# A change to a kernel

A Trainium2 kernel in raw Bass. Each change is traced through the code before it is run; then its result is given, and at the end why.

## The inputs

From the reference program:

~~~python
D_MODEL = 1024
BATCH = 1
SEQ = 256
DEPTH = 1
HEAD_DIM = 64
DIL_GROUPS = ((128, 1), (512, 4), (2048, 16))
N_DIL_GROUPS = 3
DIL_HEADS = 4
MOBA_HEADS = 8
MOBA_BLOCK = 256
MOBA_TOPK = 3
MOBA_Q_CHUNK = 16
N_SELF_HEADS = N_DIL_GROUPS * DIL_HEADS + MOBA_HEADS
REL_BUCKETS = 32
REL_MAX_DIST = 2048
N_MEM = 256
CROSS_HEADS = 4
CROSS_HEAD_DIM = 128
PEER_HEADS = 8
PEER_N_KEYS = 128
PEER_N_EXPERTS = PEER_N_KEYS * PEER_N_KEYS
PEER_KEY_DIM = 256
PEER_TOPK = 16
PEER_TOKEN_CHUNK = 128
RMS_EPS = 1e-6
NEG_INF = -1e30
DIL_WIDTH = N_DIL_GROUPS * 3 * DIL_HEADS * HEAD_DIM
MOBA_WIDTH = 3 * MOBA_HEADS * HEAD_DIM
GATE_WIDTH = 2 * D_MODEL
IN_COLS = DIL_WIDTH + MOBA_WIDTH + GATE_WIDTH
kernel_name = 'hybrid_dilated_moba_peer_layer'
_drawn_inputs = setup_inputs
def setup_inputs(seed: int = 0) -> dict:
    key = jax.random.key(seed)
    ks = jax.random.split(key, 20)
    f32 = jnp.float32
    D = D_MODEL
    def nrm(k, shape, scale):
        return jax.random.normal(k, shape, f32) * scale
    def gain(k, shape):
        return 1.0 + 0.05 * jax.random.normal(k, shape, f32)
    wa = DIL_HEADS * HEAD_DIM
    wb = MOBA_HEADS * HEAD_DIM
    wc = CROSS_HEADS * CROSS_HEAD_DIM
    return {
        'x': nrm(ks[0], (BATCH, SEQ, D), 1.0),
        'mem': nrm(ks[1], (BATCH, N_MEM, D), 1.0),
        'rel_bias': nrm(ks[2], (REL_BUCKETS, N_SELF_HEADS), 0.5),
        'g_mix': gain(ks[3], (DEPTH, D)),
        'w_in': nrm(ks[4], (DEPTH, D, IN_COLS), D ** -0.5),
        'b_gate': nrm(ks[5], (DEPTH, GATE_WIDTH), 0.02),
        'w_branch_a': nrm(ks[6], (DEPTH, wa, D), wa ** -0.5),
        'w_branch_b': nrm(ks[7], (DEPTH, wb, D), wb ** -0.5),
        'w_out': nrm(ks[8], (DEPTH, D, D), D ** -0.5),
        'g_cross': gain(ks[9], (DEPTH, D)),
        'g_mem': gain(ks[10], (DEPTH, D)),
        'w_q_cross': nrm(ks[11], (DEPTH, D, wc), D ** -0.5),
        'w_kv_cross': nrm(ks[12], (DEPTH, D, 2 * wc), D ** -0.5),
        'w_o_cross': nrm(ks[13], (DEPTH, wc, D), wc ** -0.5),
        'g_ffn': gain(ks[14], (DEPTH, D)),
        'w_q_peer': nrm(ks[15], (DEPTH, D, PEER_HEADS * PEER_KEY_DIM), D ** -0.5),
        'peer_sub_keys': nrm(ks[16], (DEPTH, 2, PEER_N_KEYS, PEER_KEY_DIM // 2), (PEER_KEY_DIM // 2) ** -0.5),
        'peer_u': nrm(ks[17], (DEPTH, PEER_N_EXPERTS, D), D ** -0.5),
        'peer_v': nrm(ks[18], (DEPTH, PEER_N_EXPERTS, D), 0.5),
        'g_final': gain(ks[19], (D,)),
    }
def setup_inputs(seed=0):
    import zlib
    import numpy as np
    out = dict(_drawn_inputs(seed))
    spreads = {}
    factors = {'b_gate': 5.849, 'g_cross': 2.932}
    for name, (base, spread) in spreads.items():
        noise = np.random.default_rng([zlib.crc32(name.encode()), seed]).standard_normal(out[name].shape)
        drawn = base * np.exp(spread * noise) if base else spread * noise
        out[name] = jnp.asarray(drawn.astype(out[name].dtype))
    for name, factor in factors.items():
        out[name] = (out[name] * factor).astype(out[name].dtype)
    return out
~~~

## The kernel

This version passes the check below. Parts that the changes do not touch are left out, as marked.

~~~python
from contextlib import ExitStack
import numpy as np
import concourse.bass as bass
from concourse import mybir
ALU = mybir.AluOpType
ACT = mybir.ActivationFunctionType
AX = mybir.AxisListType
F32 = mybir.dt.float32
F32R = mybir.dt.float32r
U32 = mybir.dt.uint32
P = 128
D = 1024
S = 256
TILES = S // P
CHUNKS = D // P
# ... lines 16 to 18 left out
SELF_HEADS = DIL_HEADS * DIL_GROUPS + MOBA_HEADS
SOFTMAXES = DIL_HEADS + MOBA_HEADS
CROSS_HEADS, CROSS_DIM = 4, 128
PEER_HEADS, PEER_KEYS, TOPK = 8, 128, 16
# ... lines 23 to 27 left out
PAIRS = sum(n * w for _, n, w in PAIR_ROWS)
PANEL = 2048
PANELS = ([f"qkv{j}" for j in range(15)] + [f"gate{j}" for j in range(8)]
          + ["branch_a", "branch_b0", "branch_b1", "kv0", "kv1"] + [f"out{j}" for j in range(4)] + ["kv2", "kv3"]
          + [f"qcross{j}" for j in range(2)] + [f"ocross{j}" for j in range(2)]
          + [f"qpeer{j}" for j in range(PEER_HEADS)])
RAW_RING = 2
SPLIT_RING = 3
RING = 8
GROUP = 2
# ... lines 38 to 43 stand in the diff
        return [g * DIL_HEADS + r for g in range(DIL_GROUPS)]
    return [DIL_HEADS * DIL_GROUPS + r - DIL_HEADS]
def self_slots(r):
# ... lines 47 to 52 stand in the diff
        order.append((name, engine))
    for c in range(4):
        add(f"turn_mix{c}", "both")
    add("line", "dve")
    add("keys", "act")
    for j in range(15):
        add(f"qkv{j}", "act")
# ... lines 60 to 78 stand in the diff
        add(f"out{j}", "dve")
    add("kv2", "act")
    add("kv3", "act")
    for c in range(4):
        add(f"turn_cross{c}", "both")
    for j in range(2):
        add(f"qcross{j}", "act")
    for h in range(CROSS_HEADS):
        add(f"cross_score{h}", "act")
    for h in range(CROSS_HEADS + 1):
        if h < CROSS_HEADS:
# ... lines 90 to 97 stand in the diff
    for h in range(PEER_HEADS + 1):
        if h < PEER_HEADS:
            add(f"qpeer{h}", "act")
        if h >= 1:
            add(f"key_score{h - 1}", "act")
    return order
PRODUCTS = product_order()
PLACE = {name: n for n, (name, _) in enumerate(PRODUCTS)}
TAKER = {name: "dve" if e == "both" else e for name, e in PRODUCTS}
def taken_count(name):
    return sum(1 for other, _ in PRODUCTS[:PLACE[name] + 1] if TAKER[other] == TAKER[name])
def high_count(name):
    return sum(1 for _, e in PRODUCTS[:PLACE[name] + 1] if e == "both")
def last_product_of_panel(panel):
    return {"branch_a": "branchA3", "branch_b0": "branchB1", "branch_b1": "branchB3",
            "ocross0": "ocross0_1", "ocross1": "ocross1_1"}.get(panel, panel)
def build(nc, x_in, mem_in, rel_bias, panels, keys_in, experts, gain_cols, gain_rows, ident_in,
          onehot_in, mask_in, iota_in, out):
    with ExitStack() as ctx:
        def sb(name, shape, dt=F32):
            return ctx.enter_context(nc.sbuf_tensor(name, shape, dt))
        def sem(name):
            return ctx.enter_context(nc.semaphore(name))
        line_dram = nc.dram_tensor("line_scratch", [P, SELF_HEADS, LINE_PAD], F32)
        x = sb("x", [P, TILES, D])
        raw = sb("raw", [P, RAW_RING, PANEL])
        w_hi = sb("w_hi", [P, SPLIT_RING, PANEL], F32R)
        w_lo = sb("w_lo", [P, SPLIT_RING, PANEL], F32R)
        h_hi = sb("h_hi", [P, CHUNKS, S], F32R)
        h_lo = sb("h_lo", [P, CHUNKS, S], F32R)
        o_hi = sb("o_hi", [P, CHUNKS, S], F32R)
        o_lo = sb("o_lo", [P, CHUNKS, S], F32R)
        ident = sb("ident", [P, P])
        gains = sb("gains", [P, 48])
        half_b = sb("half_b", [P, 16])
        iota = sb("iota", [P, PAIRS])
        keysT = sb("keysT", [P, 2, PEER_KEYS])
        qpT = sb("qpT", [P, 2, 2, S])
        work = sb("work", [P, TOPK * PAIRS])
        neg_max = sb("neg_max", [P, SOFTMAXES, TILES])
        row_max = sb("row_max", [P, SOFTMAXES, TILES])
        row_sum = sb("row_sum", [P, SOFTMAXES, TILES])
# ... lines 140 to 143 left out
        c_inv = sb("c_inv", [P, CROSS_HEADS, TILES])
        sumsq = sb("sumsq", [P, 5, TILES])
# ... lines 146 to 151 stand in the diff
        ranked_i = sb("ranked_i", [P, 2, TOPK], U32)
        pairs = sb("pairs", [P, 2, PAIRS])
# ... lines 154 to 163 left out
        gate = sb("gate", [P, TOPK])
# ... lines 165 to 179 left out
        bias = part(7680, SELF_HEADS, S)
        probs = part(12800, SELF_HEADS, 384)
        gates = part(0, 2 * CHUNKS, S)
        probsT = part(7680, 8, 384)
        mix_xn = part(16896, TILES, D)
# ... lines 185 to 189 left out
        mem_rows = part(20480, TILES, D)
        qcT = part(0, CROSS_HEADS, S)
        c_probs = part(1024, CROSS_HEADS, TILES * S)
        c_probsT = part(3072, 2, TILES * S)
        cross_xn = part(5120, TILES, D)
# ... lines 195 to 201 stand in the diff
        h_rows = part(20480, TILES, D)
        g_ffn_row = part(11264, D)
# ... lines 204 to 209 stand in the diff
        panel_in = [sem(f"panel_in{i}") for i in range(RAW_RING)]
        w_hi_ready = sem("w_hi_ready")
        w_lo_ready = sem("w_lo_ready")
# ... lines 213 to 217 left out
        product_ready = sem("product_ready")
        taken = {"act": sem("taken_act"), "dve": sem("taken_dve")}
        sumsq_ready = sem("sumsq_ready")
# ... lines 221 to 224 left out
        half_b_ready = sem("half_b_ready")
# ... lines 226 to 232 left out
        merged_sum = sem("merged_sum")
        merged_hi = sem("merged_hi")
        merged_ready = sem("merged_ready")
# ... lines 236 to 252 left out
        out_done = sem("out_done")
        def bank(name):
# ... lines 255 to 261 stand in the diff
        block = ctx.enter_context(nc.Block())
        @block.sync
        def _(sp):
            def load_panel(n):
                if n >= RAW_RING:
                    sp.wait_ge(w_lo_ready, n - RAW_RING + 1)
# ... lines 268 to 283 stand in the diff
                load_panel(n)
                if name == "qkv4":
                    sp.wait_ge(taken["dve"], taken_count("line"))
                    sp.dma_start(line_dram.ap().rearrange("q h c -> h q c"),
                                 line[0:SELF_HEADS].unsqueeze(1).to_broadcast([SELF_HEADS, P, LINE_PAD])
                                 ).then_inc(line_out, 16)
                if name == "qkv7":
                    sp.wait_ge(line_out, 16)
                    sp.dma_start(bias, bass.AP(line_dram, P - 1, [[SELF_HEADS * LINE_PAD - 1, P],
# ... lines 293 to 299 stand in the diff
            for t in range(TILES):
                sp.wait_ge(final_ready, t + 1)
                sp.dma_start(out[0, t * P:(t + 1) * P, :], x[:, t, :]).then_inc(out_done, 16)
            sp.wait_ge(out_done, 16 * TILES)
        @block.tensor
        def _(pe):
            def begin(name):
                n = PLACE[name]
                if n >= BANKS:
                    before = PRODUCTS[n - BANKS][0]
                    pe.wait_ge(taken[TAKER[before]], taken_count(before))
                return bank(name)
            def panel(name):
                n = PANELS.index(name)
                pe.wait_ge(w_lo_ready, n + 1)
                return w_hi[:, n % SPLIT_RING, :], w_lo[:, n % SPLIT_RING, :]
# ... lines 316 to 321 left out
            def turn(stage, xn):
                pe.wait_ge(xn_ready, NORM[stage] + 1)
                for c in range(4):
                    b = begin(f"turn_{stage}{c}")
                    for k in range(2):
                        for t in range(TILES):
                            mm = pe.transpose(b[:, k * S + t * P:k * S + (t + 1) * P],
                                              xn[:, t, (2 * c + k) * P:(2 * c + k + 1) * P], ident[:])
                    mm.then_inc(product_ready, 1)
            def channels_by_tokens(name, acts_t):
                w = panel(name)
                b = begin(name)
                for blk in range(2):
                    for k in range(CHUNKS):
                        at = k * S + blk * P
                        mm = split_product(b[:, blk * S:(blk + 1) * S], cut(w, slice(None), slice(at, at + P)),
                                           cut(acts_t, slice(None), k, slice(None)), k == 0, k == CHUNKS - 1)
                mm.then_inc(product_ready, 1)
            def tokens_by_channels(name, acts_t):
                w = panel(name)
                b = begin(name)
                for t in range(TILES):
                    for k in range(CHUNKS):
                        mm = split_product(b[:, t * S:(t + 1) * S],
                                           cut(acts_t, slice(None), k, slice(t * P, (t + 1) * P)),
                                           cut(w, slice(None), slice(k * S, (k + 1) * S)), k == 0, k == CHUNKS - 1)
                mm.then_inc(product_ready, 1)
            def all_taken(name):
                for e in ("act", "dve"):
                    count = sum(1 for other, _ in PRODUCTS[:PLACE[name] + 1] if TAKER[other] == e)
                    if count:
# ... lines 353 to 360 stand in the diff
                      start=True, stop=True).then_inc(product_ready, 1)
            b = begin("keys")
            for p in range(2):
                mm = pe.transpose(b[:, p * P:(p + 1) * P], keys_rows[:, p, :], ident[:])
            mm.then_inc(product_ready, 1)
            all_taken("turn_mix3")
            for j in range(15):
                if j in VALUE_PANELS:
                    tokens_by_channels(f"qkv{j}", h)
                else:
                    channels_by_tokens(f"qkv{j}", h)
            all_taken("qkv14")
            for r in range(SOFTMAXES):
                for s, head in zip(self_slots(r), self_softmax_heads(r)):
                    b = begin(f"score{s}")
                    lo = HEAD_DIM * (head % 2)
                    q = qT[lo:lo + HEAD_DIM, head // 2, :]
# ... lines 378 to 385 stand in the diff
                    for s in self_slots(r):
                        b = begin(f"probs_t{s}")
# ... lines 388 to 393 stand in the diff
                    lo = HEAD_DIM * ((r - 1) % 2)
                    heads = self_softmax_heads(r - 1)
                    for i, head in enumerate(heads):
                        pt = probsT[:, self_slots(r - 1)[i] % 8, :]
                        v = vv[:, :, head * HEAD_DIM:(head + 1) * HEAD_DIM]
                        pe.matmul(b[lo:lo + HEAD_DIM, 0:S], v[:, 0, :], pt[:, 0:S], start=(i == 0), stop=False)
# ... lines 400 to 405 stand in the diff
                    w = panel("branch_a" if branch == "A" else f"branch_b{c // 2}")
                    width = PANEL // chunks
                    b = begin(f"branch{branch}{c}")
                    for i in range(2):
                        col = (2 * c + i) * P % width
                        for k in range(chunks):
                            at = k * width + col
                            mm = split_product(b[:, i * S:(i + 1) * S], cut(w, slice(None), slice(at, at + P)),
# ... lines 414 to 428 stand in the diff
                channels_by_tokens(f"qcross{j}", h)
            all_taken("qcross1")
            for n in range(CROSS_HEADS):
# ... lines 432 to 435 left out
                mm.then_inc(product_ready, 1)
            for n in range(CROSS_HEADS + 1):
                if n < CROSS_HEADS:
                    b = begin(f"cross_probs_t{n}")
                    pe.wait_ge(c_probs_ready, n + 1)
                    for m in range(TILES):
                        for t in range(TILES):
                            mm = pe.transpose(b[:, m * S + t * P:m * S + (t + 1) * P],
                                              c_probs[:, n, t * S + m * P:t * S + (m + 1) * P], ident[:])
                    mm.then_inc(product_ready, 1)
                if n >= 1:
                    b = begin(f"cross_o{n - 1}")
                    all_taken(f"cross_probs_t{n - 1}")
                    for m in range(TILES):
                        mm = pe.matmul(b[:, 0:S], cV[:, m, (n - 1) * P:n * P],
                                       c_probsT[:, (n - 1) % 2, m * S:(m + 1) * S],
# ... lines 452 to 460 stand in the diff
                                           cut(w, slice(None), slice(k * 512, (k + 1) * 512)),
                                           k == 0, k == CROSS_HEADS - 1)
                    mm.then_inc(product_ready, 1)
            turn("ffn", ffn_xn)
            all_taken("turn_ffn3")
            def use_group(u, t, g):
                pe.wait_ge(diag_ready, u * (TOPK // GROUP) + (g + 1))
                for s in range(g * GROUP, (g + 1) * GROUP):
                    for half in range(2):
                        at = D + half * 512
                        mm = pe.matmul(y[:, t, half * 512:(half + 1) * 512], diag[:, s % DIAGS, :],
                                       ring[:, s % RING, at:at + 512], start=False, stop=False,
                                       skip_group_check=True)
                    mm.then_inc(slot_free, 1)
            for n in range(PEER_HEADS + 1):
# ... lines 476 to 484 left out
                if n >= 1:
                    b = begin(f"key_score{n - 1}")
                    all_taken(f"qpeer{n - 1}")
                    for t in range(TILES):
                        for p in range(2):
                            mm = pe.matmul(b[:, (2 * t + p) * P:(2 * t + p + 1) * P],
                                           qpT[:, (n - 1) % 2, p, t * P:(t + 1) * P], keysT[:, p, :],
                                           start=True, stop=True)
                    mm.then_inc(product_ready, 1)
                for g in FIRST_UNIT[n]:
                    use_group(0, 0, g)
            with pe.Fori(1, PEER_HEADS) as u:
                for g in range(TOPK // GROUP):
                    use_group(u, 0, g)
            with pe.Fori(PEER_HEADS, UNITS) as u:
                for g in range(TOPK // GROUP):
                    use_group(u, 1, g)
# ... lines 502 to 515 stand in the diff
            def took(instruction):
                instruction.then_inc(taken["act"], 1)
            def squares(stage, rows):
                n = NORM[stage]
                for t in range(TILES):
                    if stage == "mix":
                        act.wait_ge(x_loaded[t], 16)
                    nc.scalar.activation(y[:, t, :], rows[:, t, :], ACT.Square,
                                         accum_out=sumsq[:, n, t:t + 1]).then_inc(sumsq_ready, 1)
            def roots(stage):
# ... lines 526 to 531 stand in the diff
                    for k in range(2):
                        i = nc.scalar.activation(dst[:, 2 * c + k, :], b[:, k * S:(k + 1) * S], ACT.Copy,
                                                 scale=gains[:, gain + 2 * c + k:gain + 2 * c + k + 1])
# ... lines 535 to 552 stand in the diff
                for t in range(TILES):
                    pr = probs[:, s0:s0 + n, t * P:t * P + (t + 1) * P]
# ... lines 555 to 587 stand in the diff
            squares("cross", x)
            roots("cross")
            for j in range(2, 4):
                pace(f"kv{j}")
                b = take(f"kv{j}")
                took(copy_kv(nc.scalar.copy, j, b, ckT, cV))
            turned("cross", h_hi, 2 * CHUNKS)
            for j in range(2):
                pace(f"qcross{j}")
                b = take(f"qcross{j}")
                took(nc.scalar.copy(qcT[:, 2 * j:2 * j + 2, :].rearrange("p a b -> p (a b)"), b))
            for h in range(CROSS_HEADS):
                b = take(f"cross_score{h}")
                act.wait_ge(c_neg_ready, h + 1)
                for t in range(TILES):
                    i = nc.scalar.activation(c_probs[:, h, t * S:(t + 1) * S], b[:, t * S:(t + 1) * S], ACT.Exp,
# ... lines 604 to 616 stand in the diff
                act.wait_ge(top_ready, n)
                nc.scalar.activation(top_exp[:], top[:], ACT.Exp, bias=neg_top[:, 0:1],
                                     accum_out=top_sum[:, 0:1]).then_inc(top_exp_ready, 1)
# ... lines 620 to 623 left out
            by_unit = scores.rearrange("p (t h k) -> p t h k", t=TILES, h=PEER_HEADS)
            for h in range(PEER_HEADS + 1):
                if h < PEER_HEADS:
                    pace(f"qpeer{h}")
                    b = take(f"qpeer{h}")
# ... lines 629 to 642 left out
            def final_squares(t):
                nc.scalar.activation(x[:, t, :], y[:, t, :], ACT.Square,
                                     accum_out=sumsq[:, NORM["final"], t:t + 1]).then_inc(sumsq_ready, 1)
                act.wait_ge(meansq_ready, NORM["final"] + t + 1)
                nc.scalar.activation(root[:, NORM["final"], t:t + 1], meansq[:, NORM["final"], t:t + 1],
                                     ACT.Sqrt).then_inc(root_ready, 1)
            act.wait_ge(slot_free, RING + PEER_HEADS * TOPK)
# ... lines 650 to 655 left out
        def _(dve):
            def take(name):
                dve.wait_ge(product_ready, PLACE[name] + 1)
                return bank(name)
# ... lines 660 to 673 stand in the diff
                nc.vector.tensor_scalar(meansq[:, n, :], sumsq[:, n, :], 1.0 / D, EPS, ALU.mult, ALU.add
                                        ).then_inc(meansq_ready, 1)
# ... lines 676 to 678 left out
            def normalise(stage, rows, xn):
                inverse_roots(stage)
                for t in range(TILES):
                    i = nc.vector.tensor_scalar(xn[:, t, :], rows[:, t, :], rstd[:, NORM[stage], t:t + 1], None,
                                                ALU.mult)
                i.then_inc(xn_ready, 1)
            def turned(stage, hi, lo, gain):
                for c in range(4):
                    b = take(f"turn_{stage}{c}")
                    dve.wait_ge(high_ready, high_count(f"turn_{stage}{c}"))
                    for k in range(2):
                        n = 2 * c + k
                        i = nc.vector.scalar_tensor_tensor(lo[:, n, :], b[:, k * S:(k + 1) * S],
                                                           gains[:, gain + n:gain + n + 1],
# ... lines 693 to 707 stand in the diff
                dve.wait_ge(row_inv_ready, r + 1)
                s0, n = self_slots(r)[0], len(self_slots(r))
                for t in range(TILES):
                    pr = probs[:, s0:s0 + n, t * P:t * P + (t + 1) * P]
                    i = nc.vector.tensor_scalar(pr, pr, row_inv[:, r, t:t + 1], None, ALU.mult)
                i.then_inc(probs_ready, 1)
            dve.wait_ge(bias_in, 16)
            for r in range(SOFTMAXES):
                s0, n = self_slots(r)[0], len(self_slots(r))
                for s, head in zip(self_slots(r), self_softmax_heads(r)):
                    b = take(f"score{s}")
                    nc.vector.scalar_tensor_tensor(probs[:, s, 0:P], b[:, 0:P], HEAD_DIM ** -0.5,
                                                   bias[:, head, P:S], ALU.mult, ALU.add)
                    took(nc.vector.scalar_tensor_tensor(probs[:, s, P:3 * P], b[:, P:3 * P], HEAD_DIM ** -0.5,
                                                        bias[:, head, :], ALU.mult, ALU.add))
                dve.wait_ge(taken["dve"], taken_count(f"score{s}"))
# ... lines 724 to 726 left out
                i.then_inc(row_max_ready, 1)
# ... lines 728 to 774 stand in the diff
                pace(f"out{j}")
                b = take(f"out{j}")
                xs = x[:, :, j * S:(j + 1) * S]
                took(nc.vector.tensor_tensor(xs, xs, b.rearrange("p (t c) -> p t c", t=TILES), ALU.add))
            normalise("cross", x, cross_xn)
            pace("kv2")
            pace("kv3")
            turned("cross", h_hi, h_lo, 2 * CHUNKS)
            pace("qcross0")
            pace("qcross1")
            for h in range(CROSS_HEADS):
                b = take(f"cross_score{h}")
# ... lines 787 to 791 left out
            for h in range(CROSS_HEADS + 2):
                if h < CROSS_HEADS:
                    dve.wait_ge(taken["act"], taken_count(f"cross_score{h}"))
                    nc.vector.reciprocal(c_inv[:, h, :], c_sum[:, h, :]).then_inc(c_inv_ready, 1)
                    dve.wait_ge(c_inv_ready, h + 1)
                    for t in range(TILES):
                        pr = c_probs[:, h, t * S:(t + 1) * S]
                        i = nc.vector.tensor_scalar(pr, pr, c_inv[:, h, t:t + 1], None, ALU.mult)
                    i.then_inc(c_probs_ready, 1)
                if 1 <= h <= CROSS_HEADS:
                    b = take(f"cross_probs_t{h - 1}")
                    if h >= 3:
                        dve.wait_ge(product_ready, PLACE[f"cross_o{h - 3}"] + 1)
                    took(nc.vector.tensor_copy(c_probsT[:, (h - 1) % 2, :], b))
                if h >= 2:
                    b = take(f"cross_o{h - 2}")
# ... lines 808 to 816 stand in the diff
            normalise("ffn", x, ffn_xn)
            turned("ffn", h_hi, h_lo, 3 * CHUNKS)
            dve.wait_ge(rows_in, 16)
            dve.wait_ge(xn_ready, NORM["ffn"] + 1)
            for t in range(TILES):
                i = nc.vector.tensor_tensor(h_rows[:, t, :], ffn_xn[:, t, :], g_ffn_row, ALU.mult)
            i.then_inc(h_rows_ready, 1)
            STEPS = 14
            def route(u, first_head_scores=None):
# ... lines 826 to 831 left out
                if first_head_scores is not None:
                    dve.wait_ge(taken["act"], first_head_scores)
# ... lines 834 to 847 left out
                at = 0
# ... lines 849 to 871 left out
            def gate_weights(u):
# ... lines 873 to 875 left out
                nc.vector.tensor_scalar(gate[:], top_exp[:], top_inv[:, 0:1], None, ALU.mult).then_inc(gate_step, 1)
# ... lines 877 to 898 left out
            for h in range(PEER_HEADS + 1):
                if h < PEER_HEADS:
                    pace(f"qpeer{h}")
                if h == FIRST_SOFTMAX:
# ... lines 903 to 914 stand in the diff
                use_unit(u, 0)
            with dve.Fori(PEER_HEADS, UNITS - 1) as u:
                gate_weights(u)
                route(u + 1)
                use_unit(u, 1)
            def finish(t):
                n = NORM["final"]
                dve.wait_ge(sumsq_ready, TILES * n + t + 1)
                nc.vector.tensor_scalar(meansq[:, n, t:t + 1], sumsq[:, n, t:t + 1], 1.0 / D, EPS, ALU.mult, ALU.add
# ... lines 924 to 927 left out
                nc.vector.scalar_tensor_tensor(x[:, t, :], y[:, t, :], rstd[:, n, t:t + 1], g_final_row,
                                               ALU.mult, ALU.mult).then_inc(final_ready, 1)
# ... lines 930 to 934 left out
        @block.gpsimd
# ... lines 936 to 943 stand in the diff
                    wait_apart(pool, slot_free, u * TOPK + (s + 1))
# ... lines 945 to 952 left out
def copy_kv(copy, j, b, ckT, cV):
    if j < 2:
        return copy(ckT[:, 2 * j:2 * j + 2, :].rearrange("p a b -> p (a b)"), b)
# ... lines 956 to 981 left out
    for at in range(LINE):
# ... lines 983 to 992 left out
    return np.eye(P, dtype=np.float32), onehot, mask, iota
# ... lines 994 to 996 left out
def kernel(**inputs):
# ... lines 998 to 1001 left out
    kv = column_panels(a["w_kv_cross"][0])
# ... lines 1003 to 1008 left out
    gain_cols = np.concatenate([a[g].reshape(-1, P).T for g in ("g_mem", "g_mix", "g_cross", "g_ffn", "b_gate")], axis=1)
    ident, onehot, mask, iota = shape_constants()
# ... lines 1011 to 1025 left out
~~~

## The check

Each version is built for the chip and then run in the instruction-level simulator with its race detector on. The run must end, and the outputs must be finite and agree with the reference within bounds. A version can fail by a data race, a semaphore race, a deadlock, NaN or inf, wrong values, a read of memory that it has not written, or a refusal by the build. The simulator fills memory that was never written with NaN and refuses most reads of bytes that still belong to an earlier tile.

## Change 1, to the kernel above

~~~diff
--- before.py
+++ after.py
@@ -38,6 +38,7 @@
 DIAGS = 4
 FIRST_UNIT = [[], [], [], [0], [1], [2], [3], [4], [5, 6, 7]]
 FIRST_SOFTMAX = 1
+SECOND_ROUTE = 5
 BANKS = 4
 def self_softmax_heads(r):
     if r < DIL_HEADS:
@@ -47,6 +48,8 @@
     if r < DIL_HEADS:
         return [r * DIL_GROUPS + g for g in range(DIL_GROUPS)]
     return [DIL_HEADS * DIL_GROUPS + r - DIL_HEADS]
+GATE_AFTER_SCORES = {3: 0, 7: 1}
+GATE_AFTER_TURN = {1: 2, 3: 3, 5: 4, 7: 5, 9: 6, 11: 7}
 def product_order():
     order = []
     def add(name, engine):
@@ -60,19 +63,21 @@
     for r in range(SOFTMAXES):
         for s in self_slots(r):
             add(f"score{s}", "dve")
-    for j in range(8):
-        add(f"gate{j}", "act")
+        if r in GATE_AFTER_SCORES:
+            add(f"gate{GATE_AFTER_SCORES[r]}", "act")
     for r in range(SOFTMAXES + 1):
         if r < SOFTMAXES:
             for s in self_slots(r):
                 add(f"probs_t{s}", ("act", "dve")[s % 2])
+        if r in GATE_AFTER_TURN:
+            add(f"gate{GATE_AFTER_TURN[r]}", "act")
         if r >= 1:
             add(f"self_o{r - 1}", "both")
+    for c in range(4):
+        add(f"turn_mem{c}", "both")
     for branch in "AB":
         for c in range(4):
             add(f"branch{branch}{c}", "dve")
-    for c in range(4):
-        add(f"turn_mem{c}", "both")
     add("kv0", "act")
     add("kv1", "act")
     for j in range(4):
@@ -90,8 +95,8 @@
             add(f"cross_probs_t{h}", "dve")
         if h >= 1:
             add(f"cross_o{h - 1}", "both")
-    for j in range(2):
-        for t in range(TILES):
+    for t in range(TILES):
+        for j in range(2):
             add(f"ocross{j}_{t}", "dve")
     for c in range(4):
         add(f"turn_ffn{c}", "both")
@@ -146,6 +151,7 @@
         meansq = sb("meansq", [P, 5, TILES])
         root = sb("root", [P, 5, TILES])
         rstd = sb("rstd", [P, 5, TILES])
+        spare = sb("spare", [P, 1])
         key_cur = sb("key_cur", [P, 2, PEER_KEYS])
         key_rest = sb("key_rest", [P, 2, PEER_KEYS])
         ranked = sb("ranked", [P, 2, 2, TOPK])
@@ -195,7 +201,6 @@
         ffn_xn = part(7168, TILES, D)
         ckT = part(9216, CROSS_HEADS, S)
         cV = part(10240, TILES, CROSS_HEADS * CROSS_DIM)
-        merged = work[:, 0:3 * S].rearrange("p (n c) -> p n c", n=3)
         pick = work[:].rearrange("p (k c) -> p k c", k=TOPK)
         ring = part(0, RING, 2 * D)
         scores = arena[:, 16384:16384 + TILES * PEER_HEADS * 2 * PEER_KEYS]
@@ -204,6 +209,7 @@
         g_final_row = raw[:, (len(PANELS) - 2) % RAW_RING, 0:D]
         ps = ctx.enter_context(nc.psum_tensor("ps", [P, BANKS, 512], F32))
         y = ctx.enter_context(nc.psum_tensor("y", [P, TILES, D], F32))
+        first_in = sem("first_in")
         small_in = sem("small_in")
         x_loaded = [sem(f"x_loaded{t}") for t in range(TILES)]
         mem_loaded = sem("mem_loaded")
@@ -255,7 +261,13 @@
             return ps[:, PLACE[name] % BANKS, :]
         NORM = {"mix": 0, "mem": 1, "cross": 2, "ffn": 3, "final": 4}
         UNITS = TILES * PEER_HEADS
-        SMALL = 7
+        SMALL = 5
+        def gate_pair(j):
+            if j in GATE_AFTER_SCORES.values():
+                return qpT[:, j, :, :]
+            return gates[:, 2 * j:2 * j + 2, :]
+        def merged(c):
+            return gates[:, c:c + 2, :]
         def wait_apart(eng, semaphore, value):
             eng.wait_ge(semaphore, value)
             eng.nop(nofuse=True)
@@ -268,16 +280,16 @@
                 sp.dma_start(raw[:, n % RAW_RING, :], panels[n]).then_inc(panel_in[n % RAW_RING], 16)
             for t in range(TILES):
                 sp.dma_start(x[:, t, :], x_in[0, t * P:(t + 1) * P, :]).then_inc(x_loaded[t], 16)
+            sp.dma_start(ident[:], ident_in).then_inc(first_in, 16)
+            sp.dma_start(gains[:], gain_cols).then_inc(first_in, 16)
             load_panel(0)
-            sp.dma_start(ident[:], ident_in).then_inc(small_in, 16)
-            sp.dma_start(gains[:], gain_cols).then_inc(small_in, 16)
             load_panel(1)
-            sp.dma_start(mem_rows, mem_in.rearrange("b (t p) d -> p (b t) d", p=P)).then_inc(mem_loaded, 16)
             sp.dma_start(iota[:], iota_in).then_inc(small_in, 16)
             sp.dma_start(rel_sb[0:rel_bias.shape[0]], rel_bias).then_inc(small_in, 16)
             sp.dma_start(onehot[0:rel_bias.shape[0]], onehot_in).then_inc(small_in, 16)
             sp.dma_start(line_mask[0:SELF_HEADS], mask_in).then_inc(small_in, 16)
             sp.dma_start(keys_rows, keys_in.rearrange("p k c -> k p c")).then_inc(small_in, 16)
+            sp.dma_start(mem_rows, mem_in.rearrange("b (t p) d -> p (b t) d", p=P)).then_inc(mem_loaded, 16)
             for n, name in enumerate(PANELS):
                 if n < RAW_RING:
                     continue
@@ -293,7 +305,7 @@
                                                                   [LINE_PAD, SELF_HEADS], [1, S]])
                                  ).then_inc(bias_in, 16)
                 if name == "qcross0":
-                    sp.wait_ge(merged_ready, CHUNKS)
+                    sp.wait_ge(merged_ready, CHUNKS // 2)
                     sp.dma_start(g_ffn_row, gain_rows[0:1].to_broadcast([P, D])).then_inc(rows_in, 16)
             sp.wait_ge(w_lo_ready, len(PANELS) - 1)
             sp.dma_start(g_final_row, gain_rows[1:2].to_broadcast([P, D])).then_inc(final_row_in, 16)
@@ -353,8 +365,9 @@
                         pe.wait_ge(taken[e], count)
             h = (h_hi, h_lo)
             o = (o_hi, o_lo)
+            pe.wait_ge(first_in, 32)
+            turn("mix", mix_xn)
             pe.wait_ge(small_in, 16 * SMALL)
-            turn("mix", mix_xn)
             nb = rel_bias.shape[0]
             b = begin("line")
             pe.matmul(b[0:SELF_HEADS, 0:LINE_PAD], rel_sb[0:nb], onehot[0:nb],
@@ -378,8 +391,8 @@
                     k = kT[lo:lo + HEAD_DIM, head // 2, :]
                     pe.matmul(b[:, 0:P], q[:, 0:P], k[:, 0:P], start=True, stop=True)
                     pe.matmul(b[:, P:3 * P], q[:, P:S], k, start=True, stop=True).then_inc(product_ready, 1)
-            for j in range(8):
-                channels_by_tokens(f"gate{j}", h)
+                if r in GATE_AFTER_SCORES:
+                    channels_by_tokens(f"gate{GATE_AFTER_SCORES[r]}", h)
             for r in range(SOFTMAXES + 1):
                 if r < SOFTMAXES:
                     pe.wait_ge(probs_ready, r + 1)
@@ -388,6 +401,8 @@
                         for i in range(3):
                             mm = pe.transpose(b[:, i * P:(i + 1) * P], probs[:, s, i * P:(i + 1) * P], ident[:])
                         mm.then_inc(product_ready, 1)
+                if r in GATE_AFTER_TURN:
+                    channels_by_tokens(f"gate{GATE_AFTER_TURN[r]}", h)
                 if r >= 1:
                     b = begin(f"self_o{r - 1}")
                     all_taken(f"probs_t{self_slots(r - 1)[-1]}")
@@ -400,6 +415,7 @@
                         mm = pe.matmul(b[lo:lo + HEAD_DIM, P:S], v[:, 1, :], pt[:, S:3 * P],
                                        start=False, stop=(i == len(heads) - 1))
                     mm.then_inc(product_ready, 1)
+            turn("mem", mem_rows)
             all_taken(f"self_o{SOFTMAXES - 1}")
             for branch, first_chunk, chunks in (("A", 0, 2), ("B", 2, 4)):
                 for c in range(4):
@@ -414,15 +430,14 @@
                                                cut(o, slice(None), first_chunk + k, slice(None)),
                                                k == 0, k == chunks - 1)
                     mm.then_inc(product_ready, 1)
-            turn("mem", mem_rows)
             all_taken("turn_mem3")
             for j in range(2):
-                channels_by_tokens(f"kv{j}", o)
-            pe.wait_ge(merged_ready, CHUNKS)
+                channels_by_tokens(f"kv{j}", h)
+            pe.wait_ge(merged_ready, CHUNKS // 2)
             for j in range(4):
-                tokens_by_channels(f"out{j}", h)
+                tokens_by_channels(f"out{j}", o)
             for j in range(2, 4):
-                tokens_by_channels(f"kv{j}", o)
+                tokens_by_channels(f"kv{j}", h)
             turn("cross", cross_xn)
             all_taken("turn_cross3")
             for j in range(2):
@@ -452,9 +467,9 @@
                                        start=(m == 0), stop=(m == TILES - 1))
                     mm.then_inc(product_ready, 1)
             all_taken(f"cross_o{CROSS_HEADS - 1}")
-            for j in range(2):
-                w = panel(f"ocross{j}")
-                for t in range(TILES):
+            for t in range(TILES):
+                for j in range(2):
+                    w = panel(f"ocross{j}")
                     b = begin(f"ocross{j}_{t}")
                     for k in range(CROSS_HEADS):
                         mm = split_product(b, cut(o, slice(None), k, slice(t * P, (t + 1) * P)),
@@ -502,14 +517,15 @@
         @block.scalar
         def _(act):
             split = [0]
+            def split_panel(n):
+                act.wait_ge(panel_in[n % RAW_RING], 16 * (n // RAW_RING + 1))
+                if n >= SPLIT_RING:
+                    act.wait_ge(product_ready, PLACE[last_product_of_panel(PANELS[n - SPLIT_RING])] + 1)
+                nc.scalar.copy(w_hi[:, n % SPLIT_RING, :], raw[:, n % RAW_RING, :]).then_inc(w_hi_ready, 1)
+                split[0] += 1
             def pace(name):
                 while split[0] <= min(PANELS.index(name) + 2, len(PANELS) - 1):
-                    n = split[0]
-                    act.wait_ge(panel_in[n % RAW_RING], 16 * (n // RAW_RING + 1))
-                    if n >= SPLIT_RING:
-                        act.wait_ge(product_ready, PLACE[last_product_of_panel(PANELS[n - SPLIT_RING])] + 1)
-                    nc.scalar.copy(w_hi[:, n % SPLIT_RING, :], raw[:, n % RAW_RING, :]).then_inc(w_hi_ready, 1)
-                    split[0] += 1
+                    split_panel(split[0])
             def take(name):
                 act.wait_ge(product_ready, PLACE[name] + 1)
                 return bank(name)
@@ -526,6 +542,8 @@
                 n = NORM[stage]
                 act.wait_ge(meansq_ready, n + 1)
                 nc.scalar.activation(root[:, n, :], meansq[:, n, :], ACT.Sqrt).then_inc(root_ready, 1)
+            def load_sqrt_table():
+                nc.scalar.activation(spare[:, 0:1], row_sum[:, 0, 0:1], ACT.Sqrt)
             def turned(stage, dst, gain):
                 for c in range(4):
                     b = take(f"turn_{stage}{c}")
@@ -535,18 +553,28 @@
                     i.then_inc(high_ready, 1)
             squares("mix", x)
             roots("mix")
-            act.wait_ge(mem_loaded, 16)
-            squares("mem", mem_rows)
-            roots("mem")
-            act.wait_ge(small_in, 16 * SMALL)
+            act.wait_ge(first_in, 32)
+            split_panel(0)
             turned("mix", h_hi, CHUNKS)
             b = take("keys")
             took(nc.scalar.copy(keysT[:].rearrange("p a b -> p (a b)"), b[:, 0:2 * P]))
             for j in range(15):
                 pace(f"qkv{j}")
+                if j == 1:
+                    act.wait_ge(mem_loaded, 16)
+                    squares("mem", mem_rows)
+                    roots("mem")
                 b = take(f"qkv{j}")
                 took(copy_qkv(nc.scalar.copy, j, b, qT, kT, vv))
             act.wait_ge(half_b_ready, 1)
+            def take_gate(j):
+                pace(f"gate{j}")
+                b = take(f"gate{j}")
+                for k in range(2):
+                    at = 2 * j + k
+                    i = nc.scalar.activation(gate_pair(j)[:, k, :], b[:, k * S:(k + 1) * S], ACT.Tanh,
+                                             bias=half_b[:, at:at + 1], scale=0.5)
+                took(i)
             for r in range(SOFTMAXES):
                 s0, n = self_slots(r)[0], len(self_slots(r))
                 act.wait_ge(neg_max_ready, r + 1)
@@ -555,33 +583,32 @@
                     i = nc.scalar.activation(pr, pr, ACT.Exp, bias=neg_max[:, r, t:t + 1],
                                              accum_out=row_sum[:, r, t:t + 1])
                 i.then_inc(exp_ready, 1)
-            for j in range(8):
-                pace(f"gate{j}")
-                b = take(f"gate{j}")
-                for k in range(2):
-                    i = nc.scalar.activation(gates[:, 2 * j + k, :], b[:, k * S:(k + 1) * S], ACT.Tanh,
-                                             bias=half_b[:, 2 * j + k:2 * j + k + 1], scale=0.5)
-                took(i)
-            pace("branch_a")
+                if r in GATE_AFTER_SCORES:
+                    take_gate(GATE_AFTER_SCORES[r])
             for r in range(SOFTMAXES + 1):
                 if r < SOFTMAXES:
                     for s in self_slots(r):
                         if TAKER[f"probs_t{s}"] == "act":
                             b = take(f"probs_t{s}")
                             took(nc.scalar.copy(probsT[:, s % 8, :], b[:, 0:384]))
+                if r in GATE_AFTER_TURN:
+                    take_gate(GATE_AFTER_TURN[r])
                 if r >= 1:
                     b = take(f"self_o{r - 1}")
                     self_o_high(nc.scalar.copy, r - 1, b, o_hi).then_inc(high_ready, 1)
+            turned("mem", h_hi, 0)
+            pace("branch_a")
             pace("branch_b0")
             pace("branch_b1")
-            for c in range(CHUNKS):
-                act.wait_ge(merged_sum, c + 1)
-                nc.scalar.copy(h_hi[:, c, :], merged[:, c % 3, :]).then_inc(merged_hi, 1)
-            turned("mem", o_hi, 0)
+            act.wait_ge(product_ready, PLACE["branchB3"] + 1)
+            for c in range(0, CHUNKS, 2):
+                act.wait_ge(merged_sum, c // 2 + 1)
+                nc.scalar.copy(o_hi[:, c:c + 2, :], merged(c)).then_inc(merged_hi, 1)
             for j in range(2):
                 pace(f"kv{j}")
                 b = take(f"kv{j}")
                 took(copy_kv(nc.scalar.copy, j, b, ckT, cV))
+            load_sqrt_table()
             for j in range(4):
                 pace(f"out{j}")
             act.wait_ge(taken["dve"], taken_count("out3"))
@@ -604,13 +631,16 @@
                                              bias=c_neg[:, h, t:t + 1], scale=CROSS_DIM ** -0.5,
                                              accum_out=c_sum[:, h, t:t + 1])
                 took(i)
+            load_sqrt_table()
             for h in range(CROSS_HEADS):
                 b = take(f"cross_o{h}")
                 nc.scalar.copy(o_hi[:, h, :], b[:, 0:S]).then_inc(high_ready, 1)
             for j in range(2):
                 pace(f"ocross{j}")
-            act.wait_ge(taken["dve"], taken_count("ocross1_1"))
-            squares("ffn", x)
+            for t in range(TILES):
+                act.wait_ge(taken["dve"], taken_count(f"ocross1_{t}"))
+                nc.scalar.activation(y[:, t, :], x[:, t, :], ACT.Square,
+                                     accum_out=sumsq[:, NORM["ffn"], t:t + 1]).then_inc(sumsq_ready, 1)
             roots("ffn")
             turned("ffn", h_hi, 3 * CHUNKS)
             def expert_softmax(n):
@@ -660,14 +690,15 @@
             def took(instruction):
                 instruction.then_inc(taken["dve"], 1)
             split = [0]
+            def split_panel(n):
+                dve.wait_ge(w_hi_ready, n + 1)
+                nc.vector.tensor_tensor(w_lo[:, n % SPLIT_RING, :], raw[:, n % RAW_RING, :],
+                                        w_hi[:, n % SPLIT_RING, :].bitcast(F32), ALU.subtract
+                                        ).then_inc(w_lo_ready, 1)
+                split[0] += 1
             def pace(name):
                 while split[0] <= min(PANELS.index(name) + 2, len(PANELS) - 1):
-                    n = split[0]
-                    dve.wait_ge(w_hi_ready, n + 1)
-                    nc.vector.tensor_tensor(w_lo[:, n % SPLIT_RING, :], raw[:, n % RAW_RING, :],
-                                            w_hi[:, n % SPLIT_RING, :].bitcast(F32), ALU.subtract
-                                            ).then_inc(w_lo_ready, 1)
-                    split[0] += 1
+                    split_panel(split[0])
             def inverse_roots(stage):
                 n = NORM[stage]
                 dve.wait_ge(sumsq_ready, TILES * (n + 1))
@@ -693,15 +724,18 @@
                                                            hi[:, n, :].bitcast(F32), ALU.mult, ALU.subtract)
                     took(i)
             normalise("mix", x, mix_xn)
-            normalise("mem", mem_rows, mem_rows)
+            dve.wait_ge(first_in, 32)
+            nc.vector.tensor_scalar(half_b[:], gains[:, 32:48], 0.5, None, ALU.mult).then_inc(half_b_ready, 1)
+            split_panel(0)
+            turned("mix", h_hi, h_lo, CHUNKS)
             dve.wait_ge(small_in, 16 * SMALL)
-            nc.vector.tensor_scalar(half_b[:], gains[:, 32:48], 0.5, None, ALU.mult).then_inc(half_b_ready, 1)
-            turned("mix", h_hi, h_lo, CHUNKS)
             b = take("line")
             took(nc.vector.tensor_tensor(line[0:SELF_HEADS], b[0:SELF_HEADS, 0:LINE_PAD], line_mask[0:SELF_HEADS],
                                          ALU.add))
             for j in range(15):
                 pace(f"qkv{j}")
+                if j == 1:
+                    normalise("mem", mem_rows, mem_rows)
             def self_inverse(r):
                 dve.wait_ge(exp_ready, r + 1)
                 nc.vector.reciprocal(row_inv[:, r, :], row_sum[:, r, :]).then_inc(row_inv_ready, 1)
@@ -728,47 +762,38 @@
                 dve.wait_ge(row_max_ready, r + 1)
                 nc.vector.tensor_scalar(neg_max[:, r, :], row_max[:, r, :], -1.0, None, ALU.mult
                                         ).then_inc(neg_max_ready, 1)
+                if r in GATE_AFTER_SCORES:
+                    pace(f"gate{GATE_AFTER_SCORES[r]}")
                 if r >= 2:
                     self_inverse(r - 2)
             self_inverse(SOFTMAXES - 2)
             self_inverse(SOFTMAXES - 1)
-            for j in range(8):
-                pace(f"gate{j}")
-            pace("branch_a")
             for r in range(SOFTMAXES + 1):
                 if r < SOFTMAXES:
                     for s in self_slots(r):
                         if TAKER[f"probs_t{s}"] == "dve":
                             b = take(f"probs_t{s}")
                             took(nc.vector.tensor_copy(probsT[:, s % 8, :], b[:, 0:384]))
+                if r in GATE_AFTER_TURN:
+                    pace(f"gate{GATE_AFTER_TURN[r]}")
                 if r >= 1:
                     b = take(f"self_o{r - 1}")
                     dve.wait_ge(high_ready, high_count(f"self_o{r - 1}"))
                     took(self_o_low(nc.vector.tensor_tensor, r - 1, b, o_hi, o_lo))
+            turned("mem", h_hi, h_lo, 0)
+            pace("branch_a")
             dve.wait_ge(gates_ready, 8)
             for c in range(4):
                 b = take(f"branchA{c}")
-                g = gates[:, 2 * c:2 * c + 2, :].rearrange("p a b -> p (a b)")
-                took(nc.vector.tensor_tensor(g, g, b, ALU.mult))
+                g = gate_pair(c).rearrange("p a b -> p (a b)")
+                took(nc.vector.tensor_tensor(merged(2 * c).rearrange("p a b -> p (a b)"), g, b, ALU.mult))
             pace("branch_b0")
-            def merge_low(c):
-                dve.wait_ge(merged_hi, c + 1)
-                nc.vector.tensor_tensor(h_lo[:, c, :], merged[:, c % 3, :], h_hi[:, c, :].bitcast(F32),
-                                        ALU.subtract).then_inc(merged_ready, 1)
             for c in range(4):
                 b = take(f"branchB{c}")
                 g = gates[:, CHUNKS + 2 * c:CHUNKS + 2 * c + 2, :].rearrange("p a b -> p (a b)")
                 took(nc.vector.tensor_tensor(g, g, b, ALU.mult))
-                dve.wait_ge(taken["dve"], taken_count(f"branchB{c}"))
-                for n in (2 * c, 2 * c + 1):
-                    nc.vector.tensor_tensor(merged[:, n % 3, :], gates[:, n, :], gates[:, CHUNKS + n, :], ALU.add
-                                            ).then_inc(merged_sum, 1)
-                    if n >= 1:
-                        merge_low(n - 1)
                 if c == 1:
                     pace("branch_b1")
-            merge_low(CHUNKS - 1)
-            turned("mem", o_hi, o_lo, 0)
             pace("kv0")
             pace("kv1")
             for j in range(4):
@@ -808,9 +833,10 @@
                     dve.wait_ge(high_ready, high_count(f"cross_o{h - 2}"))
                     took(nc.vector.tensor_tensor(o_lo[:, h - 2, :], b[:, 0:S], o_hi[:, h - 2, :].bitcast(F32),
                                                  ALU.subtract))
-            for j in range(2):
-                pace(f"ocross{j}")
-                for t in range(TILES):
+            pace("ocross0")
+            pace("ocross1")
+            for t in range(TILES):
+                for j in range(2):
                     b = take(f"ocross{j}_{t}")
                     xs = x[:, t, j * 512:(j + 1) * 512]
                     took(nc.vector.tensor_tensor(xs, xs, b, ALU.add))
@@ -903,12 +929,13 @@
                     steps = route(0, taken_count("key_score0"))
                     assert steps == STEPS
                     gate_weights(0)
-                if h == PEER_HEADS:
-                    route(1, taken_count(f"key_score{PEER_HEADS - 1}"))
+                if h == SECOND_ROUTE:
+                    route(1, taken_count("key_score1"))
                 for g in FIRST_UNIT[h]:
                     for s in range(g * GROUP, (g + 1) * GROUP):
                         dot(0, 0, s)
                     weights_diag(0, g)
+            dve.wait_ge(taken["act"], taken_count(f"key_score{PEER_HEADS - 1}"))
             with dve.Fori(1, PEER_HEADS) as u:
                 gate_weights(u)
                 route(u + 1)
@@ -936,8 +963,18 @@
         def _(pool):
             for j in range(8):
                 pool.wait_ge(taken["act"], taken_count(f"gate{j}"))
-                g = gates[:, 2 * j:2 * j + 2, :]
+                g = gate_pair(j)
                 nc.gpsimd.tensor_scalar(g, g, 0.5, 0.5, ALU.mult, ALU.add).then_inc(gates_ready, 1)
+            for c in range(4):
+                pool.wait_ge(taken["dve"], taken_count(f"branchB{c}"))
+                m = merged(2 * c)
+                nc.gpsimd.tensor_tensor(m, m, gates[:, CHUNKS + 2 * c:CHUNKS + 2 * c + 2, :], ALU.add
+                                        ).then_inc(merged_sum, 1)
+            for c in range(4):
+                pool.wait_ge(merged_hi, c + 1)
+                nc.gpsimd.tensor_tensor(o_lo[:, 2 * c:2 * c + 2, :], merged(2 * c),
+                                        o_hi[:, 2 * c:2 * c + 2, :].bitcast(F32), ALU.subtract
+                                        ).then_inc(merged_ready, 1)
             def gather(u, parity):
                 pool.wait_ge(experts_ready, u + 1)
                 for s in range(TOPK):
~~~

### Trace

**1. The hunks, in order.**
- Constants: `SECOND_ROUTE = 5`, `GATE_AFTER_SCORES`, `GATE_AFTER_TURN`.
- `product_order`: gates 0 and 1 among the scores, 2 to 7 among the probability turns, `turn_mem` before the branches, `ocross` with t outermost. This moves banks (`PLACE % 4`) and counts.
- Buffers: `spare` added. `merged` moves from `work` to `gates`; gates 0 and 1 go to `qpT`.
- Semaphores: `first_in` for `ident` and `gains`; `SMALL = 5`; `merged_ready` totals `CHUNKS // 2`.
- SP: load order. PE: same order as the products; mem in `h`, merged in `o`.
- ACT and DVE: `split_panel(0)` early, mem norm at qkv1, table preloads, per-tile ffn squares, second route earlier.
- Pool: merges and writes `o_lo`.

**2. Do the load counts agree?** `first_in` gets two DMAs of 16, and every wait is for 32, the full total. `small_in` keeps `iota`, `rel_sb`, `onehot`, `line_mask` and `keys_rows`: 5 × 16 = 80, matching `16 * SMALL`. PE waits `first_in` before `turn("mix", ...)` reads `ident`, and `small_in` before `rel_sb` and `keys_rows`. ACT dropped its `small_in` wait, but it reads keys only through `take("keys")`, which PE produces after that wait. `gains` is read by ACT and DVE after 32. No partial count is waited on, which the Trainium skill's DMA page warns against.

**3. Can the mem norm at qkv1 stall?** ACT: `split_panel(0)`, turned mix, keys, `pace("qkv0")` splits panels 1 and 2, takes qkv0, then `pace("qkv1")` splits panel 3, needing product qkv0. PE produces that with `w_lo_ready` 1, which DVE gave before `turned("mix")`. DVE's `pace("qkv1")` needs `w_hi_ready` 4, just supplied. Then ACT squares mem (`sumsq_ready` reaches 4), DVE waits `TILES * 2` = 4 and gives `meansq_ready` 2, and ACT roots. `xn_ready` becomes 2, the value `turn("mem", ...)` wants. `mem_loaded` sits on SP before panel 2, so it is not behind anything blocked. In-place writing of `mem_rows` follows ACT's reads through `sumsq_ready`.

**4. Gates inside the scores.** At r = 3 DVE gives `neg_max_ready` 4 before `pace("gate0")`, which wants panels 0 to 17 (`w_hi_ready` 18). ACT does exp 3 first, then splits 17 (slot 2, last user qkv14, finished). PE needs `w_lo_ready` 16 for gate0, already reached by `pace("qkv14")`. The bank of gate0 was score8's, taken by DVE. At r = 7, panel 18 wants product gate0, which is earlier on PE. No cycle.

**5. Where do gates 0 and 1 land while qT and kT live?** `gate_pair(0)` is `qpT[:, 0, :, :]`, [P, 2, 256], a separate allocation first used again by qpeer. Gates 2 to 7 write `gates[4:16]` only after a product that follows all scores on PE, whose matmuls complete in program order by the skill's tensor page. Score inputs are dead by then. The printed lines leave out the placement of `vv`, but `gates` was already being written before the `self_o` products in the passing order.

**6. The turns.** At r = 1 the products are probs_t3, 4, 5, gate2, self_o0. gate2's bank was probs_t2's (ACT, taken at r = 0). ACT takes probs_t4, splits 19 (needs gate1), takes gate2, then copies self_o0; DVE takes 3 and 5, paces, then takes self_o0. All three engines follow the list. Slot `8 % 8 = 0` of `probsT` is rewritten after product probs_t8, later than self_o0. At the tail: probs_t19, gate7, self_o10, self_o11, turn_mem0 to 3. turn_mem1 waits gate7 taken by ACT, which nothing in turn_mem delays.

**7. Does mem overwrite `h` too early?** ACT writes `h_hi` after `take("turn_mem0")`, so gate7's reads of `h` are complete. DVE writes `h_lo` after `high_count`, and the "both" order self_o0 to 11, turn_mem0 to 3 is the order of ACT's increments. `all_taken("turn_mem3")` guards kv0. `h` then stays mem until turn_cross, after kv3.

**8. The merge.** DVE waits `gates_ready` 8, then writes `merged(2c)` from `gate_pair(c)`: c = 0 reads `qpT` and writes `gates[0:2]`; c = 2 is in place on `gates[4:6]`; c = 3 on `gates[6:8]`. branchB multiplies `gates[8 + 2c ...]`. Pool waits `taken["dve"]` for branchB c and adds. ACT waits product branchB3 before overwriting `o_hi`, so PE's reads of `o` are over; `merged_sum` 1 to 4 matches `c // 2 + 1`. Pool writes `o_lo` after `merged_hi`, which follows that same wait. `merged_ready` reaches 4, the value PE and SP ask for. All Pool operands are SBUF, and each Q7 core stays on its own partitions, so the skill's warning on consecutive Pool instructions does not bite.

**9. Is a Pool output in F32R legal?** `o_lo` is declared F32R and the output is written under that type, with `o_hi` read through `.bitcast(F32)`, as DVE's form does. The skill forbids Pool PSUM operands and states no dtype bar here; this stays a small residual risk.

**10. Panel pacing around the branches.** `pace("branch_b0")` splits 26 and needs branchA3; that bank was turn_mem3's, taken by DVE before branchA. `pace("branch_b1")` splits 27, needs branchB1, and DVE calls it after taking B1. ACT's later wait for branchB3 needs only `w_lo_ready` 26. kv0 then splits 28, needing branchB3. It runs through.

**11. ocross with both paces first.** DVE's `pace("ocross1")` needs `w_hi_ready` 40; panel 39 reuses slot 0, so ACT waits product ocross0_1. That product's bank was cross_o2's, already taken, and ocross1_0 needs `w_lo_ready` 38, given by `pace("qcross1")`. DVE need not take any ocross product first, so no cycle closes. `last_product_of_panel` still names each panel's last use. ACT's squares of `x[:, t, :]` wait `ocross1_t`, whose count covers `ocross0_t`; for t = 0 DVE is then on the other t.

**12. `load_sqrt_table`.** It reads `row_sum[:, 0, 0:1]`, written by ACT's own exp at r = 0. ACT has since waited on DVE work that followed `exp_ready`. `spare` is one 4-byte column; nothing reads it. The space total cannot be formed, as the arena size is not printed.

**13. `route(1)` at h = 5.** It needs key_score1, and waits `taken_count("key_score1")`. Later routes inside the loop need key_score7, covered by the added wait before `Fori`. `gate_weights(0)` ran at h = 1, so the softmax of unit 0 is finished. Previously route(1) fell between groups 4 and 5; now it falls between 1 and 2, so dots still straddle it. Parts of `route` and ACT's softmax placement are left out. The steady loop also routes u + 1 before using u, which supports the overlap.

**14. Weighing.** No fault follows from the printed lines. The riskiest new access is Pool's write of `o_lo` over chunks the branches read; `act.wait_ge(product_ready, PLACE["branchB3"] + 1)` followed by `merged_hi` closes it. Remaining doubt lies in the hidden route code and the F32R output on Pool. The forecast is a pass.

Verdict before the run: it passes the check (chance of passing: 82 in 100).

### Result

The version passed the check.

## Why change 1 passed

A near version deadlocked:

~~~text
DeadlockException: Deadlock detected!
simulate(): machine quiescent with 33 timeline(s) still parked — deadlock:
  core 0 I-293: parked on SemWait { wait: SyncWait { sync_type: semaphore, id: 108, ant_name: Some("w_lo_ready"), wait_mode: sem_ge_imm, wait_value: Some(3), wait_reg: None }, receive_overhead_ns: 12 }
  core 0 I-3079: parked on SemWait { wait: SyncWait { sync_type: semaphore, id: 118, ant_name: Some("meansq_ready"), wait_mode: sem_ge_imm, wait_value: Some(2), wait_reg: None }, receive_overhead_ns: 8 }
[cut]
~~~

From that version to this one:

~~~diff
--- before.py
+++ after.py
@@ -557,12 +557,12 @@
             split_panel(0)
             turned("mix", h_hi, CHUNKS)
-            split_panel(1)
-            act.wait_ge(mem_loaded, 16)
-            squares("mem", mem_rows)
-            roots("mem")
             b = take("keys")
             took(nc.scalar.copy(keysT[:].rearrange("p a b -> p (a b)"), b[:, 0:2 * P]))
             for j in range(15):
                 pace(f"qkv{j}")
+                if j == 1:
+                    act.wait_ge(mem_loaded, 16)
+                    squares("mem", mem_rows)
+                    roots("mem")
                 b = take(f"qkv{j}")
                 took(copy_qkv(nc.scalar.copy, j, b, qT, kT, vv))
~~~

The fragile place is the mem norm, where ACT and DVE wait on each other. ACT's `roots("mem")` waits for `meansq_ready` 2. DVE gives it in `normalise("mem", mem_rows, mem_rows)`, which stands at `if j == 1:` after `pace("qkv0")` and `pace("qkv1")`. Those splits need `w_hi_ready` up to 4, so ACT must split panels 1, 2 and 3 before it enters the norm. Its own `if j == 1:`, after `pace(f"qkv{j}")`, ensures that. Panel 3 needs product qkv0, for which PE needs only `w_lo_ready` 1.

The near version ran the norm after `split_panel(1)`, with `w_hi_ready` at 2. The diff changes only ACT's lines, so DVE's order was the one shown here: its `pace("qkv0")` waited for 3 while ACT waited for `meansq_ready` 2. The message fits: I-3079 waits for `meansq_ready` 2, and the only printed wait for that value is ACT's in `roots("mem")`. I-293, on `w_lo_ready` 3, is likely PE at qkv2 or SP at panel 4, a victim of the cycle.

The rule comes from the code: each engine must reach its increment before its partner's wait blocks it. The message confirms that the machine stops otherwise. The simulator run shows this; a chip run is not run.

The trace in hindsight. The forecast was right. Step 3 decided it: it followed the splits of panels 1, 2 and 3, `w_hi_ready` 4, `sumsq_ready` 4 and `meansq_ready` 2 through both engines, the very place where the near version stopped. Step 5 left the placement of `vv` open, step 12 the space total, and step 13 rested on left-out parts of `route` and of the expert softmax. Step 9 left the Pool output in F32R open; the pass settles that the build accepts it, and that the space suffices, and shows no race from the earlier second route.

To carry over. When a block in which two engines wait on each other moves into paced loops, count on each engine what it has incremented before the block against what its partner needs to reach it.
